# A change to a kernel

A Trainium2 kernel in Tile for eight cores. Each change is traced through the code before it is run; then its result is given, and at the end why.

## The inputs

From the reference program:

~~~python
D_MODEL = 1024
BATCH = 1
SEQ = 1024
DEPTH = 2
GRID_W = 64
HEAD_DIM = D_MODEL // 16
GROUP_W = 4 * HEAD_DIM
MIX_WIDTH = 4 * GROUP_W
N_HEADS_A = 4
N_KV_A = 2
GQA_GROUP = N_HEADS_A // N_KV_A
N_HEADS_B = 4
MLA_Q_RANK = 3 * HEAD_DIM
MLA_KV_RANK = 2 * HEAD_DIM
MLA_NOPE = HEAD_DIM
MLA_ROPE = HEAD_DIM // 2
MLA_V = HEAD_DIM
N_HEADS_C = 4
DIFF_QK = HEAD_DIM // 2
DIFF_V = HEAD_DIM
N_HEADS_D = 4
NA_ROWS_MAX = 8
NA_COLS = 16
D_FF = 4 * D_MODEL
Q_BLOCK = 128
ROPE_BASE = 10000.0
EPS = 1e-6
A_COLS = (N_HEADS_A + 2 * N_KV_A) * HEAD_DIM
B_COLS = MLA_Q_RANK + MLA_KV_RANK + MLA_ROPE
C_COLS = 3 * GROUP_W
D_COLS = 3 * GROUP_W
IN_COLS = A_COLS + B_COLS + C_COLS + D_COLS
SPLITS = (A_COLS, A_COLS + B_COLS, A_COLS + B_COLS + C_COLS)
kernel_name = 'hybrid_parallel_heads_encoder'
_drawn_inputs = setup_float32
def setup_float32(seed: int = 0) -> dict:
    key = jax.random.key(0)
    ks = jax.random.split(key, 26)
    L = DEPTH
    def dense(k, fan_in, fan_out):
        return jax.random.normal(k, (L, fan_in, fan_out), jnp.float32) * fan_in ** -0.5
    def gain(k, dim):
        return 1.0 + 0.02 * jax.random.normal(k, (L, dim), jnp.float32)
    def small(k, shape, sc):
        return sc * jax.random.normal(k, shape, jnp.float32)
    return {
        'x': jax.random.normal(ks[0], (BATCH, SEQ, D_MODEL), jnp.float32),
        'norm_mix_pre': gain(ks[1], D_MODEL),
        'norm_mix_post': gain(ks[2], D_MODEL),
        'norm_mlp_pre': gain(ks[3], D_MODEL),
        'norm_mlp_post': gain(ks[4], D_MODEL),
        'w_in': dense(ks[5], D_MODEL, IN_COLS),
        'a_q_norm': gain(ks[6], HEAD_DIM),
        'a_k_norm': gain(ks[7], HEAD_DIM),
        'b_cq_norm': gain(ks[8], MLA_Q_RANK),
        'b_ckv_norm': gain(ks[9], MLA_KV_RANK),
        'b_w_uq': dense(ks[10], MLA_Q_RANK, N_HEADS_B * (MLA_NOPE + MLA_ROPE)),
        'b_w_ukv': dense(ks[11], MLA_KV_RANK, N_HEADS_B * (MLA_NOPE + MLA_V)),
        'c_lambda_q1': small(ks[12], (L, DIFF_QK), 0.1),
        'c_lambda_k1': small(ks[13], (L, DIFF_QK), 0.1),
        'c_lambda_q2': small(ks[14], (L, DIFF_QK), 0.1),
        'c_lambda_k2': small(ks[15], (L, DIFF_QK), 0.1),
        'd_rel_bias': small(ks[16], (L, N_HEADS_D, 2 * NA_ROWS_MAX - 1, 2 * NA_COLS - 1), 0.1),
        'g_out_a': gain(ks[17], GROUP_W),
        'g_out_b': gain(ks[18], GROUP_W),
        'g_out_c': gain(ks[19], DIFF_V),
        'g_out_d': gain(ks[20], GROUP_W),
        'w_out': dense(ks[21], MIX_WIDTH, D_MODEL),
        'w_up': dense(ks[22], D_MODEL, D_FF),
        'w_down': dense(ks[23], D_FF, D_MODEL),
    }
def setup_float32(seed=0):
    import zlib
    import numpy as np
    out = dict(_drawn_inputs(seed))
    spreads = {}
    factors = {'norm_mix_post': 2.98,
     'norm_mlp_pre': 3.546,
     'norm_mlp_post': 3.646,
     'a_q_norm': 7.639,
     'a_k_norm': 7.103,
     'b_cq_norm': 8.0,
     'b_ckv_norm': 3.879,
     'c_lambda_q2': 3.657,
     'c_lambda_k2': 2.975,
     'g_out_a': 5.992,
     'g_out_b': 6.314,
     'g_out_c': 8.0,
     'g_out_d': 6.119}
    for name, (base, spread) in spreads.items():
        noise = np.random.default_rng([zlib.crc32(name.encode()), seed]).standard_normal(out[name].shape)
        drawn = base * np.exp(spread * noise) if base else spread * noise
        out[name] = __import__('jax').numpy.asarray(drawn.astype(out[name].dtype))
    for name, factor in factors.items():
        out[name] = (out[name] * factor).astype(out[name].dtype)
    return out
def setup_inputs():
    return {k: jnp.asarray(v).astype(jnp.bfloat16) for k, v in setup_float32(0).items()}
~~~

## The kernel

This version passes the check below. Parts that the changes do not touch are left out, as marked.

~~~python
import math
from contextlib import ExitStack
import numpy as np
import ml_dtypes
import concourse.bass as bass
from concourse import mybir
from concourse.libnrt import PhysicalAddress, get_dma_mask_from_physical, logical_to_physical_core_id
dt = mybir.dt
AF = mybir.ActivationFunctionType
AL = mybir.AluOpType
AX = mybir.AxisListType.X
BF = dt.bfloat16
HF = dt.float16
F32 = dt.float32
L = 2
EPS = 1e-6
NEG = -30000.0
NARM = 256
FLOOR = 1.0e-25
LIMIT = 1536
PVLAG = 2
def phys(logical, parity):
    return logical_to_physical_core_id(logical, parity, trn_type="TRN2")
ALL8 = [list(range(8))]
def input_shard_spec():
    return {
        "x": (None, ("core_a", "core_b", "hbm"), None),
        "w_up": (None, None, ("core_b", "hbm")),
        "w_down": (None, ("core_b", "hbm"), None),
    }
def _tables():
    b16 = ml_dtypes.bfloat16
    t = np.arange(1024)
    inv = 10000.0 ** (-np.arange(0, 32, 2, dtype=np.float32) / 32)
    inv = inv.astype(np.float32)
    def cs(pos):
        a = pos.astype(np.float32)[:, None] * inv[None, :]
        return np.cos(a).astype(np.float32), np.sin(a).astype(np.float32)
    cr, sr = cs(t // 64)
    cc, sc = cs(t % 64)
# ... lines 41 to 71 left out
    for p in range(8):
        sb = min(max(p - 2, 0), 3)
        for qr in range(128):
# ... lines 75 to 80 left out
            m[lo:lo + 8, c0:c0 + 16] = 0.0
    return dict(rope=rope, aq=aq.reshape(32, 512).astype(np.float16), ak=akx.reshape(256, 4096).astype(np.float16),
                sq=sq.astype(np.float16), mask=mask.reshape(1024, 640).astype(b16),
                zero=np.zeros((136, 128), b16))
def kernel(tc, ins, outs):
    nc = tc.nc
    tb = {k: nc.inline_tensor(v, name="tbl_" + k) for k, v in _tables().items()}
    with ExitStack() as es:
        cp = es.enter_context(tc.tile_pool(name="const", bufs=1))
        wp = es.enter_context(tc.tile_pool(name="wts", bufs=12))
        gp = es.enter_context(tc.tile_pool(name="gat", bufs=1))
        ap_ = es.enter_context(tc.tile_pool(name="act", bufs=1))
        sp = es.enter_context(tc.tile_pool(name="small", bufs=2))
        pp = es.enter_context(tc.tile_pool(name="psum", bufs=1, space=bass.MemoryType.PSUM))
        dp = es.enter_context(tc.tile_pool(name="dram", bufs=1, space=bass.MemoryType.DRAM))
        _body(tc, nc, ins, outs, tb, cp, wp, gp, ap_, sp, pp, dp)
def _body(tc, nc, ins, outs, tb, cp, wp, gp, ap_, sp, pp, dp):
    P = 128
    pid = nc.sync.partition_id()
    pidg = nc.gpsimd.partition_id()
    sbg = nc.gpsimd.snap((0x33321000 >> (pidg * 4)) & 3, min_val=0, max_val=3)
    zrow = nc.sync.snap(((0x01222234 >> (pid * 4)) & 7) * 2, min_val=0, max_val=8)
    def SP(shape, dtype, name):
        big = math.prod(shape[1:]) * (4 if dtype == F32 else 2) >= 768
        return sp.tile(shape, dtype, name=name, tag={"tC0": "axn", "tC1": "at1", "oc": "at2", "ocsq": "asq"}.get(name, name), bufs=1 if big else 2)
    shared_ps = {}
    PS = lambda tag, name: shared_ps[tag] if tag in shared_ps else pp.tile([P, 512], F32, tag=tag, bufs={"S": 3, "T": 3, "V": 2}[tag], name=name)
    nc.scalar.preload_act_table_set("natural_log_exp_and_others")
    x = ap_.tile([P, 1024], F32, name="xres")
    xb = ap_.tile([P, 1024], BF, tag="yt", bufs=2, name="xb")
    nc.sync.dma_start(out=xb[:], in_=ins["x"][0])
    R1 = cp.tile([16, 128], BF, name="R1")
    nc.scalar.dma_start(out=R1[:], in_=ins["norm_mix_pre"].rearrange("l (k p) -> (l k) p", p=P))
    idt = cp.tile([P, 128], HF, name="idt")
    nc.scalar.dma_start(out=idt[:], in_=tb["sq"][:, 0:128])
    sqt = cp.tile([P, 640], HF, name="sqt")
    ident, J, bdiag = idt[:], sqt[:, 0:128], sqt[:, 128:640]
    R1b = cp.tile([6, 128], BF, name="R1b")
    nc.vector.memset(R1b[:], 0.0)
    G1 = cp.tile([P, 32], F32, name="G1")
    G1b = cp.tile([P, 8], F32, name="G1b")
    G2 = cp.tile([P, 32], F32, name="G2")
    epst = cp.tile([P, 1], F32, name="epst")
    nc.vector.memset(epst[:], EPS)
    last = []
    def after(ins_, dep):
        tc.add_manual_dep(ins_.ins, dep.ins.name, mybir.DependencyInfo(mybir.DependencyClass.Sync, mybir.DependencyReason.DATA), reason="order")
    def wdma(out, in_, dep=None):
        ins_ = nc.sync.dma_start(out=out, in_=in_)
        if dep is not None:
            after(ins_, dep)
        if len(last) >= 3:
            tc.add_manual_dep(ins_.ins, last[-3].ins.name,
                              mybir.DependencyInfo(mybir.DependencyClass.Sync, mybir.DependencyReason.DATA),
                              reason="throttle")
        last.append(ins_)
    def load_win(l, lo, hi, dep=None):
        w = hi - lo
        t = wp.tile([P, 8, w], BF, tag="w", name="w_in_c")
        wdma(t[:], ins["w_in"][l].rearrange("(k p) n -> p k n", p=P)[:, :, lo:hi], dep)
        return t
    def load_win_all(l, between=None, part=None, c=None, dep=None):
        c = {} if c is None else c
        for nm, lo, hi in (("ck", 1120, 1376), ("cv", 1376, 1632), ("b", 512, 864), ("akv", 256, 512),
                           ("cq", 864, 1120), ("dk", 1888, 2144), ("dv", 2144, 2400),
                           ("aq", 0, 256), ("dq", 1632, 1888))[slice(None) if part is None else part]:
            if nm == "b":
                c[nm] = []
                for kh in range(2):
                    t = wp.tile([P, 4, 352], BF, tag="w", name="w_in_c")
                    wdma(t[:], ins["w_in"][l].rearrange("(k p) n -> p k n", p=P)[:, 4 * kh:4 * kh + 4, lo:hi])
                    c[nm].append(t)
            else:
                c[nm] = load_win(l, lo, hi, dep)
# ... lines 155 to 158 left out
    W = [dict(), dict()]
    def pb(nme, n):
        a_ = ins[nme][0:1, 0:1]
        return bass.AP(a_.tensor, a_.offset, [[0, P], [n, L], [1, n]])
    rope = cp.tile([P, 256], F32, name="rope")
    wuq = cp.tile([P, L, 2, 384], BF, name="wuq")
    wukv = cp.tile([P, L, 512], BF, name="wukv")
    gag = cp.tile([P, L, 2, 64], BF, name="gag")
    lamv = cp.tile([P, L, 4, 32], BF, name="lamv")
    mask = cp.tile([P, 640], BF, name="mask")
    R2 = cp.tile([32, 128], BF, name="R2")
    nc.vector.memset(R2[:], 0.0)
    gpost = cp.tile([P, L, 2, 1024], BF, name="gpost")
    hin = [gp.tile([P, 8, 128], HF, name="hin%d" % i) for i in range(3)]
    pin = [gp.tile([P, 1024], HF, name="pin%d" % i) for i in range(3)]
    id16 = cp.tile([P, 128], HF, name="id16")
    nc.scalar.mul(id16[:], ident, 16.0)
    KA = gp.tile([P, 8, 2, 128], HF, name="KA")
    KB = gp.tile([P, 8, 4, 128], HF, name="KB")
    KC = gp.tile([P, 8, 4, 128], HF, name="KC")
    KD = gp.tile([64, 8, 4, 128], HF, name="KD")
    KDw = gp.tile([P, 5, 4, 128], HF, name="KDw")
    VA = gp.tile([P, 8, 130], HF, name="VA")
    VB = gp.tile([P, 8, 262], HF, name="VB")
    VC = gp.tile([P, 8, 262], HF, name="VC")
    VD = gp.tile([P, 8, 260], HF, name="VD")
    VDw = gp.tile([P, 5, 260], HF, name="VDw")
    KAo = gp.tile([64, 2, 128], HF, name="KAo")
    KBo = gp.tile([96, 4, 128], HF, name="KBo")
    KCo = gp.tile([P, 4, 128], HF, name="KCo")
    KDo = gp.tile([64, 4, 128], HF, name="KDo")
    VAo = gp.tile([P, 2, 65], HF, name="VAo")
    VBx = gp.tile([P, 262], HF, name="VBx")
    VBo = VBx[:, 0:260].rearrange("p (h d) -> p h d", d=65)
    VCx = gp.tile([P, 262], HF, name="VCx")
    VCo = VCx[:, 0:260].rearrange("p (h d) -> p h d", d=65)
    VDo = gp.tile([P, 4, 65], HF, name="VDo")
    for t in (VAo, VBx, VCx, VDo):
        nc.gpsimd.memset(t[:], 1.0)
    sel = cp.tile([P, 4], BF, name="sel")
# ... lines 199 to 201 left out
    sel2 = cp.tile([P, 2], BF, name="sel2")
# ... lines 203 to 205 left out
    relb = cp.tile([60, L, 31], BF, name="relb")
    ones1 = cp.tile([P, 1], BF, name="ones1")
    nc.vector.memset(ones1[:], 1.0)
    onesr = cp.tile([1, P], BF, name="onesr")
    nc.vector.memset(onesr[:], 1.0)
    nc.vector.memset(KCo[:], 0.0)
    QA = gp.tile([P, 4, 128], HF, name="QA")
    QB = gp.tile([P, 4, 128], HF, name="QB")
    QC = gp.tile([P, 4, 2, 128], HF, name="QC")
    QD = gp.tile([P, 4, 128], HF, name="QD")
# ... lines 216 to 221 left out
    nmX = {"A": cp.tile([P, 4, 65], HF, name="nmXA"), "D": cp.tile([P, 4, 65], HF, name="nmXD"),
           "B": cp.tile([P, 4, 97], HF, name="nmXB"), "C0": cp.tile([P, 2, 97], HF, name="nmXC0"),
           "C1": cp.tile([P, 2, 97], HF, name="nmXC1")}
    for t in nmX.values():
        nc.gpsimd.memset(t[:], 0.0)
    Z = [dp.tile([4, 34, 128], BF, name="Z%d" % l) for l in range(L)]
    Bq = [cp.tile([P, 4, 640], BF, name="Bq%d" % l) for l in range(L)]
    def bias_zero(l):
        nc.sync.dma_start(out=Z[l][:].rearrange("h r (a c) -> (h r a) c", c=128), in_=tb["zero"][:, :])
    def bias_table(l):
        nc.sync.dma_start(out=Z[l][:, 2:17, 48:79], in_=ins["d_rel_bias"][l])
    def load_bias(l):
        for h in range(4):
            for b in range(2):
                base = Z[l][h, bass.ds(zrow + b, 10), 0:64]
                src = bass.AP(base.tensor, base.offset, [[1, 64], [128, 10], [1, 64]])
                nc.sync.dma_start(out=Bq[l][64 * b:64 * b + 64, h].rearrange("p (t k) -> p t k", k=64), in_=src)
# ... lines 239 to 276 left out
    x16 = ap_.tile([P, 1024], HF, tag="xn", bufs=1, name="x16")
    nc.gpsimd.tensor_copy(x16[:], xb[:])
    tabA = cp.tile([P, L, 2, 2, 64], F32, name="tabA")
    def make_tabA(l):
        for i in (1, 0):
            g = gag[:, l, i]
            sc_ = 0.125 if i == 0 else 1.0
            nc.gpsimd.tensor_tensor(tabA[:, l, i, 0], rope[:, 0:64], g, AL.mult)
            gv = g.rearrange("p (a b c) -> p a b c", a=2, b=2)
            rv = rope[:, 64:128].rearrange("p (a b c) -> p a b c", a=2, b=2)
            ov = tabA[:, l, i, 1].rearrange("p (a b c) -> p a b c", a=2, b=2)
            for b in range(2):
                nc.gpsimd.tensor_tensor(ov[:, :, b], rv[:, :, b], gv[:, :, 1 - b], AL.mult)
            if i == 0:
                nc.gpsimd.tensor_scalar(tabA[:, l, i], tabA[:, l, i], sc_, None, AL.mult)
    lam = cp.tile([P, L], F32, name="lam")
    def make_lam(l):
        pr = SP([P, 2, 32], F32, name="pr")
        lv = lamv[:, l].rearrange("p (a b) d -> p a b d", b=2)
        nc.vector.tensor_mul(pr[:], lv[:, :, 0], lv[:, :, 1])
        s2 = SP([P, 2], F32, name="s2")
        nc.vector.reduce_sum(s2[:], pr[:], axis=AX)
        e2 = SP([P, 2], F32, name="e2")
        nc.scalar.activation(e2[:], s2[:], AF.Exp)
        li = 0.8 - 0.6 * math.exp(-0.3 * l)
        nc.vector.scalar_tensor_tensor(lam[:, l:l + 1], e2[:, 0:1], li, e2[:, 1:2], AL.add, AL.subtract)
    def cols(R, G, n):
        pt = PS("T", "cols")
        nc.tensor.matmul(pt[:, 0:n], lhsT=R[:], rhs=ident[0:n, 0:n], start=True, stop=True)
        nc.vector.tensor_copy(G[:, 0:n], pt[:, 0:n])
    cols(R1, G1, 16)
    def out_gains():
        cols(R2, G2, 32)
        for i in range(L):
            li = 0.8 - 0.6 * math.exp(-0.3 * i)
            nc.vector.tensor_scalar(G2[:, 28 + i:29 + i], G2[:, 28 + i:29 + i], 1.0 - li, None, AL.mult)
    def gather(l, key):
        return {"A": G2[:, 16 + 2 * l:18 + 2 * l], "B": G2[:, 20 + 2 * l:22 + 2 * l],
                "D": G2[:, 24 + 2 * l:26 + 2 * l], "C": G2[:, 28 + l:29 + l]}[key]
    def rstd(ms, n):
        t = sp.tile([P, 8], F32, name="rt", bufs=4)
        nc.scalar.activation(t[:, 0:n], ms, AF.Ln, bias=epst[:, 0:1])
        r = sp.tile([P, 8], F32, name="rr", bufs=4)
        nc.scalar.activation(r[:, 0:n], t[:, 0:n], AF.Exp, scale=-0.5)
        return r
    def ln_exp(src, bias=0.0, scale=1.0):
        t = sp.tile([P, 8], F32, name="rt", bufs=4)
        nc.scalar.activation(t[:, 0:1], src, AF.Ln, bias=bias, scale=scale)
        r = sp.tile([P, 8], F32, name="rr", bufs=4)
        nc.scalar.activation(r[:, 0:1], t[:, 0:1], AF.Exp, scale=-0.5)
        return r[:, 0:1]
    def diag(*r):
        d_ = sp.tile([P, 128], HF, name="dg", tag="dg", bufs=3)
        nc.vector.tensor_scalar(d_[:], ident, r[0], r[1] if len(r) > 1 else None, AL.mult, *([AL.mult] if len(r) > 1 else []))
        return d_
    def to_hT(srcs, gain):
        hT = ap_.tile([P, 8, 128], HF, tag="hT", bufs=2, name="hT")
# ... lines 334 to 346 left out
    ms = cp.tile([P, 1], F32, name="ms")
    def first_norm():
        sq_ = ap_.tile([P, 1024], BF, tag="po", bufs=2, name="sqx")
        ss = SP([P, 1], F32, name="ssx")
        nc.scalar.activation(sq_[:], xb[:], AF.Square, scale=1.0 / 32, accum_out=ss[:])
        nc.gpsimd.tensor_scalar(ms[:], ss[:], EPS, None, AL.add)
        return to_hT([(xb, diag(ln_exp(ss[:], epst[:, 0:1])))], G1[:, 0:8])
    def scale_y(ys, g, late=None):
        ss = SP([P, 3], F32, name="ssy")
        t = ap_.tile([P, 1024], BF, tag="yt", bufs=2, name="t")
# ... lines 357 to 371 left out
    def add_norm(ys, g, gain, late=None):
        t, r = scale_y(ys, g, late)
        bc = SP([P, 3], F32, name="bc")
        jk = [ap_.tile([P, 1024], BF, tag="po", bufs=2, name="jk") for _ in range(2)]
# ... lines 376 to 381 left out
        dt_ = sp.tile([P, 128], HF, name="dg", tag="dg", bufs=3)
# ... lines 383 to 390 left out
        return hT
    def warm(n, pin=False):
        ps = PS("T", "warm")
        for _ in range(n):
            i_ = nc.tensor.matmul(ps[:], lhsT=ident, rhs=sqt[:, 128:640], start=True, stop=True, skip_group_check=True)
            if pin:
                tc.keep_in_program_order(i_)
    junk = ap_.tile([P, 512], BF, name="junk")
    junkv = ap_.tile([P, 256], BF, name="junkv")
    def transpose2(src, gain, dst, ks, d=None):
        ps = PS("T", "tp")
        for i, k in enumerate(ks):
            nc.tensor.matmul(ps[:, 128 * i:128 * i + 128], lhsT=src[:, 128 * k:128 * k + 128], rhs=ident if d is None else d, start=True, stop=True)
        n = len(ks)
        nc.vector.tensor_tensor(dst[:, ks[0]:ks[0] + n], ps[:, 0:128 * n].rearrange("p (k f) -> p k f", f=128),
                                gain.rearrange("p (k o) -> p k o", o=1).to_broadcast([P, n, 128]), AL.mult)
    for l in range(L):
        with tc.collective(replica_groups=ALL8, shared_outs=[KA[0:64], KB[0:96], KC[0:32], KC[64:96], KD[:], VA[:], VB[:], VC[:], VD[:]], sems=9) as cc:
# ... lines 409 to 416 left out
            def bcast(key, out, in_):
                s = sems.pop(0)
                pat = "R p h f -> S p R h f" if len(in_.shape) == 3 else "R p f -> S p R f"
                inc = cc.remote_dma_broadcast_einops(out, in_, remote_sem=s, repeat=pat)
                waits.setdefault(key, []).append((s, inc, out))
            def arrive(key):
                for s, inc, o in waits[key]:
                    cc.wait_inc(s, inc, acquire=[o])
            def projT(w, ncol):
                ps = PS("S", "pT")
                for j in range(ncol // 128):
                    for k in range(8):
                        nc.tensor.matmul(ps[:, 128 * j:128 * j + 128], lhsT=w[:, k, 128 * j:128 * j + 128], rhs=hT[:, k], start=(k == 0), stop=(k == 7))
                return ps
            def proj(w, ncol, tag):
                ps = PS(tag, "pj")
                for k in range(8):
                    rhs = w[k // 4][:, k % 4, 0:ncol] if isinstance(w, list) else w[:, k, 0:ncol]
                    nc.tensor.matmul(ps[:, 0:ncol], lhsT=hT[:, k], rhs=rhs, start=(k == 0), stop=(k == 7))
                return ps
            def vcopy(vo, ps, lo, n):
                return nc.scalar.copy(vo[:, :, 0:64], ps[:, lo:lo + 64 * n].rearrange("p (h d) -> p h d", d=64))
            def c_scatter(dst, ps, scale):
                for g in range(4):
                    m = g % 2
                    o = dst[64 * m:64 * m + 32].rearrange("p (j g) f -> p j g f", g=2)[:, :, g // 2]
                    i = ps[32 * g:32 * g + 32, 0:256].rearrange("p (j f) -> p j f", f=128)
                    nc.scalar.mul(o, i, scale)
            def d_scatter(dst, ps, scale):
                for g in range(2):
                    o = dst[0:64].rearrange("p (j g) f -> p j g f", g=2)[:, :, g]
                    i = ps[64 * g:64 * g + 64, 0:256].rearrange("p (j f) -> p j f", f=128)
                    if g % 2 == 0:
                        nc.scalar.mul(o, i, scale)
                    else:
                        nc.vector.tensor_scalar(o, i, scale, None, AL.mult)
            def cq_scatter(ps, scale):
                for g in range(4):
                    m = g % 2
                    o = QC[64 * m:64 * m + 32, :, m].rearrange("p (j g) f -> p j g f", g=2)[:, :, g // 2]
                    i = ps[32 * g:32 * g + 32, 0:256].rearrange("p (j f) -> p j f", f=128)
                    nc.scalar.mul(o, i, scale)
# ... lines 459 to 480 left out
            osb = ap_.tile([P, 1024], HF, tag="osb", bufs=1, name="osb")
            mT = ap_.tile([P, 8, 128], HF, tag="mT", bufs=1, name="mT")
            ys = []
            def mm(o, a, b, start):
                nc.tensor.matmul(o, lhsT=a, rhs=b, start=start, stop=True, skip_group_check=True)
            class GroupC:
                key = "C"
                def __init__(self, g, fast):
                    self.g, self.fast = g, fast
                def fin(self):
                    pvv = self.pvb[:, 0:260].rearrange("p (h m d) -> p h m d", h=2, m=2)
                    rs = SP([P, 2, 2], F32, name="rsC")
                    if self.fast:
                        nc.vector.tensor_scalar(good[:, 4 * self.g:4 * self.g + 4], self.pvb[:, 64:260:65], FLOOR, None, AL.is_ge)
                    nc.vector.tensor_scalar(rs[:], pvv[:, :, :, 64], 1.0e-30, None, AL.max)
                    nc.vector.reciprocal(rs[:], rs[:])
                    nc.vector.tensor_scalar(rs[:, :, 1], rs[:, :, 1], lam[:, l:l + 1], None, AL.mult)
                    t_ = SP([P, 2, 2, 64], F32, name="tC0")
                    nc.vector.tensor_tensor(t_[:], pvv[:, :, :, 0:64], rs[:].rearrange("p h (m o) -> p h m o", o=1).to_broadcast([P, 2, 2, 64]), AL.mult)
                    oc = SP([P, 2, 64], F32, name="ocC")
                    nc.gpsimd.tensor_tensor(oc[:], t_[:, :, 0], t_[:, :, 1], AL.subtract)
                    self.oc = oc
                def fin2(self):
                    oc = self.oc
                    ss = SP([P, 2], F32, name="ssC")
                    for h in range(2):
                        nc.vector.scalar_tensor_tensor(junkv[:, 0:64], oc[:, h], 1.0 / 64, oc[:, h], AL.mult, AL.mult, accum_out=ss[:, h:h + 1])
                    r = rstd(ss[:], 2)
                    o = osb[:, 512 + 128 * self.g:640 + 128 * self.g].rearrange("p (h d) -> p h d", d=64)
                    nc.vector.tensor_tensor(o, oc[:], r[:, 0:2].rearrange("p (h o) -> p h o", o=1).to_broadcast([P, 2, 64]), AL.mult)
                def finT(self):
                    transpose2(osb, gather(l, "C"), mT, [4 + self.g])
            class GroupH:
                def __init__(self, key, off, fast=False):
                    self.key, self.off, self.fast, self.d = key, off, fast, None
                def fin(self):
                    pvv = self.pvb[:, 0:260].rearrange("p (h d) -> p h d", d=65)
                    rs = SP([P, 4], F32, name="rsF")
                    if self.key == "D":
                        if self.fast:
                            nc.vector.tensor_scalar(good[:, 8:12], pvv[:, :, 64], FLOOR, None, AL.is_ge)
                        nc.vector.tensor_scalar(rs[:], pvv[:, :, 64], 1.0e-30, None, AL.max)
                        nc.vector.reciprocal(rs[:], rs[:])
                    else:
                        nc.vector.reciprocal(rs[:], pvv[:, :, 64])
                    o = osb[:, self.off:self.off + 256]
                    nc.vector.tensor_tensor(o.rearrange("p (h d) -> p h d", d=64), pvv[:, :, 0:64], rs[:].rearrange("p (h o) -> p h o", o=1).to_broadcast([P, 4, 64]), AL.mult)
                    self.o = o
                def fin2(self):
                    o = self.o
                    ss = SP([P, 1], F32, name="ssF")
                    nc.vector.scalar_tensor_tensor(junkv[:, 0:256], o, 1.0 / 256, o, AL.mult, AL.mult, accum_out=ss[:])
                    self.r = rstd(ss[:], 1)[:, 0:1]
                    self.d = None if self.key == "A" else diag(self.r)
                def finT(self):
                    k = self.off // 128
                    transpose2(osb, gather(l, self.key), mT, [k, k + 1], self.d and self.d[:])
            def c_own(g, ps):
                bd = bdiag[:, 256 * g:256 * g + 256].rearrange("p (h o f) -> p h o f", h=2, o=1)
                mm(ps[:].rearrange("p (h m f) -> p h m f", h=2, m=2), ident, bd.to_broadcast([P, 2, 2, 128]), True)
            def parts_C(g, fast):
                grp, out = GroupC(g, fast), []
                mx = SP([P, 2, 2, 3], F32, name="mxC")
                nmt = nmX["C%d" % g]
                def S_own(ps):
                    c_own(g, ps)
                    for i in range(4):
                        mm(ps[:, 128 * i:128 * i + 128], QC[:, 2 * g + i // 2, i % 2], KCo[:, 2 * g + i // 2], False)
                    nc.vector.tensor_reduce(mx[:, :, :, 0:1], ps[:].rearrange("p (h m f) -> p h m f", h=2, m=2), AX, AL.max)
                def T_own(st):
                    c_own(g, st)
                    for h in range(2):
                        mm(st[:, 256 * h:256 * h + 256], KCo[:, 2 * g + h], QC[:, 2 * g + h], False)
                for h in range(2):
                    hh = 2 * g + h
                    def S(ps, m, c, h=h, hh=hh):
                        mm(ps[:], QC[:, hh, m], KC[:, 4 * c:4 * c + 4, hh], True)
                        nc.vector.reduce_max(mx[:, h, m, 1 + c:2 + c], ps[:], axis=AX)
                    def nm(h=h):
                        nc.vector.tensor_reduce(nmt[:, h, 32:97:64], mx[:, h], AX, AL.max, negate=True)
                    def nmT(h=h, hh=hh):
                        pt = PS("T", "nmT")
                        mm(pt[0:97, 0:128], nmt[:, h], ident, True)
                        nc.scalar.copy(QC[32:33, hh, 0], pt[32:33, 0:128])
                        nc.vector.tensor_copy(QC[96:97, hh, 1], pt[96:97, 0:128])
                    def T(st, kp, hh=hh):
                        for j in range(2):
                            mm(st[:, 256 * j:256 * j + 256], KC[:, 2 * kp + j, hh], QC[:, hh], True)
                    Ss = [lambda ps, m=m, c=c, S=S: S(ps, m, c) for m in range(2) for c in range(2)]
                    Ts = [(lambda st, kp=kp, T=T: T(st, kp),
                           [(2 * h + i % 2, VC[:, 2 * kp + i // 2, 65 * hh:65 * hh + 65]) for i in range(4)]) for kp in range(4)]
                    if h == 0:
                        Ss = [S_own] + Ss
                    else:
                        Ts.append((T_own, [(i, VCo[:, 2 * g + i // 2]) for i in range(4)]))
                    out.append(dict(grp=grp, S=Ss, T=Ts, nm=nm, nmT=nmT, first=None, last=h == 1, start=h == 0))
                return out
            def parts_AB(key, K, Vt, Q, row, hk, off):
                grp, out = GroupH(key, off), []
                nmt = nmX[key]
                for half_ in range(2):
                    h0 = 2 * half_
                    mx = SP([P, 2, 2], F32, name="mxA")
                    def S(ps, h, c, h0=h0, mx=mx):
                        mm(ps[:], Q[:, h0 + h], K[:, 4 * c:4 * c + 4, (h0 + h) // hk], True)
                        nc.vector.reduce_max(mx[:, h, c:c + 1], ps[:], axis=AX)
                    def nm(h0=h0, mx=mx):
                        nc.vector.tensor_reduce(nmt[:, h0:h0 + 2, row:row + 1], mx[:], AX, AL.max, negate=True)
                    def nmT(h0=h0):
                        pt = PS("T", "nmT")
                        for i in range(2):
                            mm(pt[0:row + 1, 128 * i:128 * i + 128], nmt[:, h0 + i], ident, True)
                        nc.scalar.copy(Q[row:row + 1, h0:h0 + 2], pt[row:row + 1, 0:256].rearrange("p (h f) -> p h f", h=2))
                    def T(st, kp, h0=h0):
                        for j in range(2):
                            for h in range(0, 2, hk):
                                mm(st[:, 256 * j + 128 * h:256 * j + 128 * (h + hk)], K[:, 2 * kp + j, (h0 + h) // hk], Q[:, h0 + h:h0 + h + hk], True)
                    Ss = [lambda ps, h=h, c=c, S=S: S(ps, h, c) for h in range(2) for c in range(2)]
                    Ts = []
                    for kp in range(4):
                        V = []
                        for i in range(4):
                            hv = (h0 + i % 2) // hk
                            V.append((h0 + i % 2, Vt[:, 2 * kp + i // 2, 65 * hv:65 * hv + 65]))
                        Ts.append((lambda st, kp=kp, T=T: T(st, kp), V))
                    out.append(dict(grp=grp, S=Ss, T=Ts, nm=nm, nmT=nmT, first=(lambda: arrive(key)) if half_ == 0 else None, last=half_ == 1, start=half_ == 0))
                return out
            def part_D(fast):
                mx = SP([P, 4, 5], F32, name="mxD")
                def first():
                    arrive("D")
                    nc.gpsimd.dma_start(out=KDw[0:64], in_=KD[:, bass.ds(sbg, 5)])
                    nc.gpsimd.dma_start(out=VDw[:], in_=VD[:, bass.ds(sbg, 5)])
                def S(ps, u):
                    mm(ps[:].rearrange("p (h f) -> p h f", h=4), J, Bq[l][:, :, 128 * u:128 * u + 128], True)
                    for h in range(4):
                        mm(ps[:, 128 * h:128 * h + 128], QD[:, h], KDw[:, u, h], False)
                    nc.vector.tensor_reduce(mx[:, :, u:u + 1], ps[:].rearrange("p (h f) -> p h f", h=4), AX, AL.max)
                def nm():
                    nc.vector.tensor_reduce(nmX["D"][:, :, 64:65], mx[:], AX, AL.max, negate=True)
                def nmT():
                    pt = PS("T", "nmT")
                    for i in range(4):
                        mm(pt[0:65, 128 * i:128 * i + 128], nmX["D"][:, i], ident, True)
                    nc.vector.tensor_copy(QD[64:65].rearrange("p h f -> p (h f)"), pt[64:65, :])
                def T(st, u):
                    for h in range(4):
                        mm(st[:, 128 * h:128 * h + 128], Bq[l][:, h, 128 * u:128 * u + 128], J, h == 0)
                        mm(st[:, 128 * h:128 * h + 128], KDw[:, u, h], QD[:, h], False)
                return [dict(grp=GroupH("D", 768, fast), S=[lambda ps, u=u: S(ps, u) for u in range(5)],
                             T=[(lambda st, u=u: T(st, u), [(i, VDw[:, u, 65 * i:65 * i + 65]) for i in range(4)]) for u in range(5)],
                             nm=nm, nmT=nmT, first=first, last=True, start=True)]
            def w_out(ys, ks):
                for n in range(2):
                    for k in ks:
                        mm(ys[n][:], mT[:, k], wout[k // 2][:, k % 2, 512 * n:512 * n + 512], k in (0, 4))
            late = []
            def unit(p, u, fast):
                st = PS("T", "st")
                PT = ap_.tile([P, 4, 128], BF if fast else HF, tag="PT", bufs=4, name="PT")
                p["T"][u][0](st)
                nc.scalar.activation(PT[:].rearrange("p h f -> p (h f)"), st[:], AF.Exp, bias=negs[p["grp"].key == "D"][:, 0:1] if fast else 0.0)
                return PT
            def pv_unit(p, u, PT):
                g = p["grp"]
                if u == 0 and p["start"]:
                    g.pvb = PS("V", "pv")
                for i, (col, V) in enumerate(p["T"][u][1]):
                    mm(g.pvb[:, 65 * col:65 * col + 65], PT[:, i], V, u == 0 and p["start"] and i == 0)
            good = SP([P, 12], BF, name="good")
            flag = SP([1, 1], dt.int32, name="flag")
            def set_flag():
                gs = PS("T", "gs")
                mm(gs[0:1, 0:12], ones1[:], good[:], True)
                fl = SP([1, 1], F32, name="flf")
                nc.vector.reduce_sum(fl[:], gs[0:1, 0:12], axis=AX)
                nc.vector.tensor_copy(flag[:], fl[:])
            def attention():
                pC = parts_C(0, True) + parts_C(1, True)
                pB = parts_AB("B", KB, VB, QB, 96, 1, 256)
                pA = parts_AB("A", KA, VA, QA, 64, 2, 0)
                pD = part_D(True)
                Tu = [(p, u) for p in pC + pB + pD + pA for u in range(len(p["T"]))]
                N = len(Tu)
                extra, PTs = {}, {}
                at = lambda k, f: extra.setdefault(k, []).append(f)
                slots = iter(list(range(8, 16)) + [17, 19, 21, 23, 25, 26, 27, 28])
                for p in pB + pA:
                    if p["first"]:
                        at(6 if p in pB else 10, p["first"])
                    for S in p["S"]:
                        k = next(slots)
                        at(k, lambda S=S: S(PS("S", "s")))
                    at(k, p["nm"])
                    at(k + 3, p["nmT"])
                at(7, pD[0]["first"])
                at(13, lambda: qd_norm(kqs[1][:, 1:2], 64.0 / 256))
                at(15, lambda: bound(1, VB, 1.03 * 16, True))
                at(21, lambda: spread(1))
                at(37, set_flag)
                if l == 0:
                    at(10, out_gains)
                for k in range(N + PVLAG):
                    if k < N:
                        p, u = Tu[k]
                        PTs[k] = unit(p, u, p in pC)
                    j = k - PVLAG
                    if j >= 0:
                        p, u = Tu[j]
                        pv_unit(p, u, PTs.pop(j))
                        if p["last"] and u == len(p["T"]) - 1:
                            g = p["grp"]
                            g.fin()
                            if g.key != "A":
                                at(k + 2, g.fin2)
                                at(k + (5 if g.key == "D" else 8), g.finT)
                    for f in extra.pop(k, []):
                        f()
                    if k == N - 3:
                        ys.extend(PS("S", "y") for _ in range(2))
                        w_out(ys, (4, 5))
                    yield
                assert not extra
                w_out(ys, (2, 3))
                g.finT()
                g.fin2()
                w_out(ys, (6, 7))
                ev = [ap_.tile([P, 512], F32, tag="po", bufs=2, name="ev") for _ in range(2)]
                yd = [PS("T", "yd") for _ in range(2)]
                late.extend([yd, ev, g.r])
                save_y()
                w_out(yd, (0, 1))
            def save_y():
                for i in range(2):
                    nc.scalar.copy(late[1][i][:], ys[i][:])
            def true_max():
                one = {t: PS(t, "one") for t in "ST"}
                shared_ps.update(one)
                for p in parts_C(0, False) + parts_C(1, False) + part_D(False):
                    for S in p["S"]:
                        S(PS("S", "s"))
                    p["nm"]()
                    p["nmT"]()
                    for u in range(len(p["T"])):
                        pv_unit(p, u, unit(p, u, False))
                    if p["last"]:
                        p["grp"].fin()
                        p["grp"].fin2()
                        p["grp"].finT()
                for ks in ((4, 5), (2, 3), (6, 7)):
                    w_out(ys, ks)
                save_y()
                shared_ps.clear()
                nc.vector.memset(QD[64:65], 0.0)
                nc.vector.memset(QC[32:33, :, 0], 0.0)
                nc.vector.memset(QC[96:97, :, 1], 0.0)
            order_stack = ExitStack()
            order_stack.enter_context(tc.manual_schedule(engines={mybir.EngineType.PE}))
            att, last_kv, wout = None, None, []
            def step(n=1):
                for _ in range(n):
                    next(att)
            def norms(ps, scale, name, sl=sel, n=4):
                sq_ = ap_.tile([P, 8, 128], BF, tag="po", bufs=2, name=name)
                nc.scalar.activation(sq_[:, 0:2].rearrange("p j f -> p (j f)"), ps[:, 0:256], AF.Square, scale=scale)
                def rest(out, mul):
                    kn = PS("T", "kn")
                    for j in range(2):
                        nc.tensor.matmul(kn[:, n * j:n * j + n], lhsT=sq_[:, j], rhs=sl[:], start=True, stop=True)
                    k2 = SP([P, 1], F32, name="k2")
                    nc.vector.reduce_max(k2[:], kn[:, 0:2 * n], axis=AX)
                    nc.vector.tensor_scalar(out, k2[:], mul, None, AL.mult)
                return rest
            ps = projT(win["ck"], 256)
            c_scatter(KCo, ps, 1.0)
# ... lines 756 to 805 left out
            nc.tensor.matmul(pr_[64:96, 0:128], lhsT=krb[:], rhs=ident, start=True, stop=True)
            nc.scalar.copy(KBo[0:64].rearrange("p h f -> p (h f)"), pk[0:64, :])
            nc.vector.tensor_copy(KBo[64:96], pr_[64:96, 0:128].rearrange("p (o f) -> p o f", o=1).to_broadcast([32, 4, 128]))
            bcast("B", KB[0:96], KBo[:])
# ... lines 810 to 816 left out
            for h in range(2):
                nc.tensor.matmul(pt[0:64, 128 * h:128 * h + 128], lhsT=ko[:, h], rhs=ident, start=True, stop=True)
            nc.scalar.copy(KAo[:].rearrange("p h f -> p (h f)"), pt[0:64, 0:256])
            bcast("A", KA[0:64], KAo[:])
            kqs = [SP([P, 3], BF, name="kq%d" % i) for i in range(2)]
# ... lines 822 to 824 left out
            def bound(w, V, c, rel):
                kq, n = kqs[w], 3 if rel else 2
                nc.vector.reduce_max(kq[:, 0:1], V[:, :, 260], axis=AX)
                if rel:
                    nc.vector.memset(kq[:, 2:3], NEG)
                    nc.vector.reduce_max(kq[0:60, 2:3], relb[:, l], axis=AX)
                pt = PS("T", "kqT")
                for i in range(n):
                    nc.tensor.matmul(pt[0:1, 128 * i:128 * i + 128], lhsT=kq[:, i:i + 1], rhs=ident, start=True, stop=True)
                kq1 = SP([1, 3], F32, name="kq1")
                nc.vector.reduce_max(kq1[:, 0:n], pt[0:1, 0:128 * n].rearrange("p (a f) -> p a f", f=128), axis=AX)
                k_ = SP([1, 1], F32, name="kq2a")
                if rel:
                    nc.vector.tensor_scalar(k_[:], kq1[:, 0:1], -c, kq1[:, 2:3], AL.mult, AL.subtract)
                else:
                    nc.vector.tensor_scalar(k_[:], kq1[:, 0:1], -c, None, AL.mult)
                nc.vector.scalar_tensor_tensor(kq2[w][:], kq1[:, 1:2], -c, k_[:], AL.mult, AL.add)
            def spread(w):
                pt = PS("T", "kqb")
                nc.tensor.matmul(pt[:, 0:1], lhsT=onesr[:], rhs=kq2[w][:], start=True, stop=True)
                nc.vector.tensor_copy(negs[w][:], pt[:, 0:1])
            arrive("C")
            bound(0, VC, 1.03 * 128 * 32.0 ** -0.5, False)
            ps = proj(win["aq"], 256, "V")
            qa = a_rope(ps, 4, 0, "q")
# ... lines 850 to 860 left out
            ps = projT(win["dq"], 256)
            d_scatter(QD, ps, 0.125)
            qd_norm = norms(ps, 0.125, "qsq", sel2, 2)
            pq = PS("T", "pqb")
            nc.tensor.matmul(pq[:, 0:384], lhsT=cqT[:, 0], rhs=wuq[:, l, 0], start=True, stop=False)
            nc.tensor.matmul(pq[:, 0:384], lhsT=cqT[0:64, 1], rhs=wuq[0:64, l, 1], start=False, stop=True)
            qo = SP([P, 4, 96], HF, name="qo")
            pqv = pq[:, 0:384].rearrange("p (h d) -> p h d", d=96)
            nc.scalar.mul(qo[:, :, 0:64], pqv[:, :, 0:64], 96.0 ** -0.5)
            q1 = SP([P, 4, 32], F32, name="q1")
            q2 = SP([P, 4, 32], F32, name="q2")
            bcr = lambda t, n: t.rearrange("p (o d) -> p o d", o=1).to_broadcast([P, 4, n])
            nc.vector.tensor_mul(q1[:], pqv[:, :, 64:96], bcr(rope[:, 128:160], 32))
            nc.vector.tensor_mul(q2[:, :, 0:16], pqv[:, :, 80:96], bcr(rope[:, 160:176], 16))
# ... lines 875 to 878 left out
            for h in range(4):
                nc.tensor.matmul(pt[0:64, 128 * h:128 * h + 128], lhsT=qa[:, h], rhs=ident, start=True, stop=True)
            nc.scalar.copy(QA[0:64].rearrange("p h f -> p (h f)"), pt[0:64, :])
            step(1)
            pt = PS("T", "qbT")
            for h in range(4):
                nc.tensor.matmul(pt[0:96, 128 * h:128 * h + 128], lhsT=qo[:, h], rhs=ident, start=True, stop=True)
            nc.scalar.copy(QB[0:96].rearrange("p h f -> p (h f)"), pt[0:96, :])
            if l == 0:
                nc.gpsimd.memset(KB[96:128], 1.0)
                nc.gpsimd.memset(KA[64:128], 1.0)
                nc.gpsimd.memset(KDw[64:128], 1.0)
            for i in range(4):
                t = wp.tile([P, 2, 1024], BF, tag="w", name="w_out_c")
                wdma(t[:], ins["w_out"][l].rearrange("(k p) n -> p k n", p=P)[:, 2 * i:2 * i + 2], last_kv if i == 0 else None)
                wout.append(t)
            up, dn = [], []
            for c in range(4):
                t = wp.tile([P, 8, 256], BF, tag="w", name="w_up_c")
                wdma(t[:], ins["w_up"][l].rearrange("(k p) n -> p k n", p=P)[:, :, 256 * c:256 * c + 256])
                up.append(t)
            for c in range(4):
                t = wp.tile([P, 2, 1024], BF, tag="w", name="w_dn_c")
                wdma(t[:], ins["w_down"][l].rearrange("(k p) n -> p k n", p=P)[:, 2 * c:2 * c + 2])
                dn.append(t)
            if l == 0:
                nc.sync.dma_start(out=gpost[:, :, 0], in_=pb("norm_mix_post", 1024))
                nc.sync.dma_start(out=gpost[:, :, 1], in_=pb("norm_mlp_post", 1024))
                bias_zero(1)
                bias_table(1)
                load_bias(1)
            for h in range(4):
                nc.gpsimd.tensor_tensor(Bq[l][:, h], Bq[l][:, h], mask[:], AL.add)
            for _ in att:
                pass
            fv = nc.values_load(flag[:], min_val=0, max_val=1536)
            order_stack.close()
        with tc.If(fv < LIMIT, preferred_fallthrough_block=False):
            true_max()
        warm(14, True)
        last_layer = l == L - 1
        XO = [KC[:].rearrange("p r h f -> p r (h f)").bitcast(BF), KB[:].rearrange("p r h f -> p r (h f)").bitcast(BF)]
        so = [t[:] for t in hin + pin] + ([KC[:], KB[:]] if last_layer else [])
        with tc.collective(replica_groups=ALL8, shared_outs=so, sems=8 if last_layer else 6, alternate_barrier_sems=True) as cc:
            hs, psm = cc.sems[0:3], cc.sems[3:6]
            hT = add_norm(ys, gpost[:, l, 0], G2[:, 8 * l:8 * l + 8], late)
            def send(items):
                for arm in tc.SwitchCoreId([mybir.EngineType.Pool], n=NARM):
                    base = arm.logical - arm.logical % 8
                    for peer, o, i, sem in items(arm.logical % 8):
                        ps_, pd_ = (phys(base + r, arm.node_id_4 & 1) for r in (arm.logical % 8, peer))
                        to = PhysicalAddress.from_phys(pd_)
                        cc.remote_dma(o, i, remote_sem=sem, pid=to.pnc, routing_id=to.rid, dma_engine_mask=get_dma_mask_from_physical(ps_, pd_))
            send(lambda r: [(r ^ s_, hin[s_ - 1][:], hT[:], hs[s_ - 1]) for s_ in (1, 2, 3)])
            if not last_layer:
                W[l + 1]["in"] = load_win_all(l + 1, part=slice(0, 3))
            fT = ap_.tile([P, 8, 4, 128], BF, tag="fT", bufs=1, name="fT")
            for s_ in range(4):
# ... lines 937 to 939 left out
                for g in range(2):
# ... lines 941 to 945 left out
                    rl = ap_.tile([P, 4, 128], HF, tag="rl", bufs=2, name="rl")
                    nc.scalar.activation(rl[:].rearrange("p j f -> p (j f)"), ps[:], AF.Relu)
                    nc.vector.tensor_mul(fT[:, 4 * g:4 * g + 4, s_], rl[:], rl[:])
            for s_ in (1, 2, 3, 0):
                ys = [PS("ST"[s_ % 2], "y") for _ in range(2)]
                for n in range(2):
                    for k in range(8):
                        nc.tensor.matmul(ys[n][:], lhsT=fT[:, k, s_], rhs=dn[k // 2][:, k % 2, 512 * n:512 * n + 512], start=(k == 0), stop=(k == 7 and s_ > 0), skip_group_check=True)
                    if s_:
                        if n == 0:
                            po = ap_.tile([P, 1024], HF, tag="po", bufs=2, name="po")
                            nc.scalar.mul(po[:, 0:512], ys[0][:], 1.0 / 16)
                        else:
                            last_po = nc.vector.tensor_scalar(po[:, 512:1024], ys[1][:], 1.0 / 16, None, AL.mult)
                            send(lambda r: [(r ^ s_, pin[s_ - 1][:], po[:], psm[s_ - 1])])
            for n in range(2):
                for t in (1, 2, 3):
                    if n == 0:
                        cc.wait_inc(psm[t - 1], 16, acquire=[pin[t - 1][:]])
                    nc.tensor.matmul(ys[n][:], lhsT=id16[:], rhs=pin[t - 1][:, 512 * n:512 * n + 512], start=False, stop=(t == 3), skip_group_check=True)
            if not last_layer:
                load_win_all(l + 1, part=slice(3, None), c=W[l + 1]["in"], dep=last_po)
                warm(12, True)
                pending = (ys, gpost[:, l, 1])
            if last_layer:
                ov = outs[0][0].rearrange("(r p) f -> p r f", p=P)
                xo = ap_.tile([P, 1024], BF, tag="xn", bufs=1, name="xo")
                t, r = scale_y(ys, gpost[:, l, 1])
                for i in range(2):
                    h = slice(512 * i, 512 * i + 512)
                    last_x = nc.vector.scalar_tensor_tensor(xo[:, h], t[:, h], r, x[:, h], AL.mult, AL.add)
                XV = XO
                for arm in tc.SwitchCoreId([mybir.EngineType.Pool], n=NARM):
                    rank = arm.logical % 8
                    at = [phys(arm.logical - rank + r, arm.node_id_4 & 1) for r in range(8)]
                    mask_ = get_dma_mask_from_physical(at[rank], at[0])
                    to = PhysicalAddress.from_phys(at[0])
                    for i in range(2):
                        cc.remote_dma(XV[i][:, rank], xo[:, 512 * i:512 * i + 512], remote_sem=cc.sems[6 + i], pid=to.pnc, routing_id=to.rid, dma_engine_mask=mask_)
                    if rank == 0:
                        for i in range(2):
                            inc = sum(bin(get_dma_mask_from_physical(a_, at[0])).count("1") for a_ in at)
                            cc.wait_inc(cc.sems[6 + i], inc, acquire=[XO[i]])
                for i in range(2):
# ... lines 990 to 992 left out
~~~

## The check

Each version is built for the chip and then run in the instruction-level simulator with its race detector on. The run must end, and the outputs must be finite and agree with the reference within bounds. A version can fail by a data race, a semaphore race, a deadlock, NaN or inf, wrong values, a read of memory that it has not written, or a refusal by the build. The simulator fills memory that was never written with NaN and refuses most reads of bytes that still belong to an earlier tile. Tile gives a tile its slot at its first write; tiles of one tag take their slots in the order in which the code first writes them, while other ready work may be reordered; a deadlock over slots is found when the kernel is built.

## Change 1, to the kernel above

~~~diff
--- before.py
+++ after.py
@@ -17,7 +17,7 @@
 NEG = -30000.0
 NARM = 256
 FLOOR = 1.0e-25
-LIMIT = 1536
+FORCE = 0
 PVLAG = 2
 def phys(logical, parity):
     return logical_to_physical_core_id(logical, parity, trn_type="TRN2")
@@ -635,9 +635,11 @@
                     for k in ks:
                         mm(ys[n][:], mT[:, k], wout[k // 2][:, k % 2, 512 * n:512 * n + 512], k in (0, 4))
             late = []
-            def unit(p, u, fast):
+            def PTt(fast):
+                return ap_.tile([P, 4, 128], BF if fast else HF, tag="PT", bufs=4, name="PT")
+            def unit(p, u, fast, PT=None):
                 st = PS("T", "st")
-                PT = ap_.tile([P, 4, 128], BF if fast else HF, tag="PT", bufs=4, name="PT")
+                PT = PT or PTt(fast)
                 p["T"][u][0](st)
                 nc.scalar.activation(PT[:].rearrange("p h f -> p (h f)"), st[:], AF.Exp, bias=negs[p["grp"].key == "D"][:, 0:1] if fast else 0.0)
                 return PT
@@ -648,13 +650,40 @@
                 for i, (col, V) in enumerate(p["T"][u][1]):
                     mm(g.pvb[:, 65 * col:65 * col + 65], PT[:, i], V, u == 0 and p["start"] and i == 0)
             good = SP([P, 12], BF, name="good")
-            flag = SP([1, 1], dt.int32, name="flag")
-            def set_flag():
+            flags = [SP([1, 1], dt.int32, name="flag%d" % i) for i in range(2)]
+            span = [(0, 8), (8, 12)]
+            def set_flag(w):
+                a, b = span[w]
                 gs = PS("T", "gs")
-                mm(gs[0:1, 0:12], ones1[:], good[:], True)
+                mm(gs[0:1, 0:b - a], ones1[:], good[:, a:b], True)
                 fl = SP([1, 1], F32, name="flf")
-                nc.vector.reduce_sum(fl[:], gs[0:1, 0:12], axis=AX)
-                nc.vector.tensor_copy(flag[:], fl[:])
+                nc.vector.reduce_sum(fl[:], gs[0:1, 0:b - a], axis=AX)
+                nc.vector.tensor_copy(flags[w][:], fl[:])
+            fvs = {}
+            def load_flag(w):
+                fvs[w] = nc.values_load(flags[w][:], min_val=0, max_val=128 * (span[w][1] - span[w][0]))
+            def redo(w, parts):
+                with tc.If(fvs[w] < 128 * (span[w][1] - span[w][0]) + FORCE, preferred_fallthrough_block=False):
+                    one = {t: PS(t, "one") for t in "ST"}
+                    shared_ps.update(one)
+                    PT = PTt(False)
+                    for p in parts(False):
+                        for S in p["S"]:
+                            S(PS("S", "s"))
+                        p["nm"]()
+                        p["nmT"]()
+                        for u in range(len(p["T"])):
+                            pv_unit(p, u, unit(p, u, False, PT))
+                        if p["last"]:
+                            p["grp"].fin()
+                            p["grp"].fin2()
+                            p["grp"].finT()
+                    shared_ps.clear()
+                    if w:
+                        nc.vector.memset(QD[64:65], 0.0)
+                    else:
+                        nc.vector.memset(QC[32:33, :, 0], 0.0)
+                        nc.vector.memset(QC[96:97, :, 1], 0.0)
             def attention():
                 pC = parts_C(0, True) + parts_C(1, True)
                 pB = parts_AB("B", KB, VB, QB, 96, 1, 256)
@@ -677,7 +706,11 @@
                 at(13, lambda: qd_norm(kqs[1][:, 1:2], 64.0 / 256))
                 at(15, lambda: bound(1, VB, 1.03 * 16, True))
                 at(21, lambda: spread(1))
-                at(37, set_flag)
+                at(23, lambda: set_flag(0))
+                at(27, lambda: load_flag(0))
+                at(33, lambda: redo(0, lambda fast: parts_C(0, fast) + parts_C(1, fast)))
+                at(35, lambda: set_flag(1))
+                at(38, lambda: load_flag(1))
                 if l == 0:
                     at(10, out_gains)
                 for k in range(N + PVLAG):
@@ -704,36 +737,14 @@
                 w_out(ys, (2, 3))
                 g.finT()
                 g.fin2()
+                redo(1, part_D)
                 w_out(ys, (6, 7))
                 ev = [ap_.tile([P, 512], F32, tag="po", bufs=2, name="ev") for _ in range(2)]
                 yd = [PS("T", "yd") for _ in range(2)]
+                for i in range(2):
+                    nc.scalar.copy(ev[i][:], ys[i][:])
+                w_out(yd, (0, 1))
                 late.extend([yd, ev, g.r])
-                save_y()
-                w_out(yd, (0, 1))
-            def save_y():
-                for i in range(2):
-                    nc.scalar.copy(late[1][i][:], ys[i][:])
-            def true_max():
-                one = {t: PS(t, "one") for t in "ST"}
-                shared_ps.update(one)
-                for p in parts_C(0, False) + parts_C(1, False) + part_D(False):
-                    for S in p["S"]:
-                        S(PS("S", "s"))
-                    p["nm"]()
-                    p["nmT"]()
-                    for u in range(len(p["T"])):
-                        pv_unit(p, u, unit(p, u, False))
-                    if p["last"]:
-                        p["grp"].fin()
-                        p["grp"].fin2()
-                        p["grp"].finT()
-                for ks in ((4, 5), (2, 3), (6, 7)):
-                    w_out(ys, ks)
-                save_y()
-                shared_ps.clear()
-                nc.vector.memset(QD[64:65], 0.0)
-                nc.vector.memset(QC[32:33, :, 0], 0.0)
-                nc.vector.memset(QC[96:97, :, 1], 0.0)
             order_stack = ExitStack()
             order_stack.enter_context(tc.manual_schedule(engines={mybir.EngineType.PE}))
             att, last_kv, wout = None, None, []
@@ -911,10 +922,7 @@
                 nc.gpsimd.tensor_tensor(Bq[l][:, h], Bq[l][:, h], mask[:], AL.add)
             for _ in att:
                 pass
-            fv = nc.values_load(flag[:], min_val=0, max_val=1536)
             order_stack.close()
-        with tc.If(fv < LIMIT, preferred_fallthrough_block=False):
-            true_max()
         warm(14, True)
         last_layer = l == L - 1
         XO = [KC[:].rearrange("p r h f -> p r (h f)").bitcast(BF), KB[:].rearrange("p r h f -> p r (h f)").bitcast(BF)]
~~~

### Trace

**Step 1. Hunks in order.**
- `LIMIT` goes, `FORCE = 0` comes.
- `unit` gains an optional `PT`; `PTt` makes the tile (tag PT, bufs 4).
- `flag` becomes `flags[0..1]`, [1,1] int32. `set_flag(w)` sums `good[:, 0:8]` or `good[:, 8:12]` through a T bank.
- `load_flag(w)` calls `values_load`. `redo(w, parts)` is a `tc.If` that recomputes C or D; it uses one S, one T, V tiles and one PT.
- `at(37, set_flag)` becomes entries at 23, 27, 33, 35 and 38.
- The tail of `attention` gets `redo(1, part_D)` before `w_out(ys, (6, 7))`. `save_y` is inlined and `late.extend` follows it. `true_max` goes.
- The `values_load` and the `If` after the collective go.

**Step 2. The unit timetable.** Each `parts_C` gives 4 + 5 = 9 units, so C0 is 0..8 and C1 is 9..17. B is 18..25, D 26..30, A 31..38; N = 39. The loop runs k = 0..40 with j = k − 2. `fin` falls at k = 10 (C0), 19 (C1), 27 (B), 32 (D) and 40 (A). C0 has fin2 at 12 and finT at 18; C1 at 21 and 27; B at 29 and 35; D at 34 and 37. The latest extra key is 38, so `assert not extra` holds.

**Step 3. Are the `good` columns written before each sum?** `GroupC.fin` writes columns 0..3 at k = 10 and 4..7 at k = 19; `set_flag(0)` runs at 23. D writes 8..11 at 32, inside `pv_unit`'s branch, and `set_flag(1)` runs at 35. The matmul has lhsT [128,1] and rhs [128,8] or [128,4], both bf16, with output [1,8] or [1,4] in one bank. The sums are at most 1024 and 512, matching `128 * (b - a)` both as `max_val` and as limit. All good means 1024 < 1024 is false, so no redo. The flag is written at 23 and loaded at 27, then 35 and 38: the register load reads bytes already written under the same tile.

**Step 4. Does redo 0 come after the normal C results and before their use?** C1's `finT` at 27 writes `mT[:, 5]`; the redo at 33 overwrites `osb[:, 512:768]` and `mT[:, 4:6]`. The first reader, `w_out(ys, (4, 5))`, is at k == N − 3 = 36. Tile records these as same-tile dependencies. Closed by `if k == N - 3`.

**Step 5. V slots at k = 33.** C0 takes slot 0, C1 slot 1, B slot 0 (C0 read out at 10), D slot 1 (C1 read out at 19). At k = 33 `pv_unit` runs first with j = 31, A's unit 0, so A's `pvb` takes slot 0 (B read out at 27). Then the redo's C0 tile needs a slot: D's `fin` at 32 was its last reader, so slot 1 is free. The redo's C1 tile follows the redo's `grp.fin()` for C0, so slot 1 again. Could this cycle? PE is kept in program order here, but `fin` for C0 on VectorE needs only earlier PE work. A's partial sum lies in another bank, and the redo's start flag clears bits only in its own bank, as the Trainium skill's PSUM page states for `first_mm`; A's later matmuls keep accumulating. No cycle.

**Step 6. S and T banks.** At 33, `ys` does not exist; S's last ordinary use is at slot 28. T's `st` tiles end at their exp. One of each is placed in `shared_ps`, and `shared_ps.clear()` runs before the generator yields, so no outside `PS` call sees them. At redo 1, `ys` holds two of three S banks and `one["S"]` is the third. T has `tp` from `g.finT()`, released by its VectorE read; `yd` comes only after the redo. Capacity holds both times.

**Step 7. PT slots.** At 33, live PTs are those of units 32 and 33 (31 was just popped). The redo adds one, used for every unit, which makes three of four. Each exp after the first must wait for the four `pv` matmuls that read the previous content; that is a write after read on one tile, which Tile orders. The types are HF for PT and HF for V. `PT or PTt(fast)` leaves the ordinary calls unchanged.

**Step 8. Small tiles.** The redo makes two `mxC` (bufs 2) and, serially, `rsC`, `ssC`, `rt`, `rr`. The fast calls' `mx` tiles are never written, so take no slot. `tC0` shares tag `axn` with one buffer; C0's is read by the GpSimd subtract before C1's is written. In redo 1, A's `g.r` stays in `rr` until `add_norm`; D adds one, two of four slots. `dg` has three buffers; earlier B and D diagonals end at 35 and 37. The added flag tiles are a few bytes.

**Step 9. Redo 1's result.** The redo's loop over `parts(False)` never calls `first`, yet `KDw` and `VDw` were filled at k = 7. The redo writes `nmX["D"]`, `QD[64:65]`, `osb[:, 768:1024]` and `mT[:, 6:8]`, all before `w_out(ys, (6, 7))`. `w_out(ys, (4, 5))` started the banks at k = 4; (2, 3) and (6, 7) accumulate once. Since `true_max`'s complete second `w_out` is gone, is any stale product left in `ys`? None: (4, 5) follows redo 0 and (6, 7) follows redo 1; B and A are never redone.

**Step 10. Rows set back.** `QC[32:33, :, 0]`, `QC[96:97, :, 1]` and `QD[64:65]` return to zero inside the branch. The fast C units that read `QC` were all issued by k = 17, fast D by 30. Layer 1 again starts from zero rows.

**Step 11. What went with the removed block?** The `If` stood after the collective; it now stands inside it and inside `manual_schedule` for PE. All `arrive` calls are traced at k ≤ 10, so `KC`, `VC`, `KD` were acquired before either branch and the branches contain no remote wait. No release of `KC` to peers moves earlier: the reads now end within the collective. `send` already branches inside a collective, though on Pool only. Weight DMAs are traced before `for _ in att`, and QB's production precedes k = 8, so they are likely issued ahead of both branches. Whether the builder takes an `If` inside a PE manual schedule is not shown.

**Step 12. The tail.** `ev` is allocated, copied from `ys`, and then `late` gets `[yd, ev, g.r]`; `add_norm` runs later and receives the same three. Neither `true_max` nor `save_y` has a printed caller left, nor `LIMIT` or `fv`.

**Step 13. Weighing.** No traced line gives a stale read, a missing slot or a wrong sum. The riskiest new access is the redo's C accumulator beside A's open one, closed by D's `fin` at k = 32 freeing the second V slot. What stays open is the branch inside the ordered region. The forecast is a pass.

Verdict before the run: it passes the check (chance of passing: 75 in 100).

### Result

The version deadlocked.

~~~text
concourse.bass_interp.DeadlockException: Deadlock detected!
Tile pv_1230 (needed by I-1203, BassTileConditionalBlock from kernel.py::666) is waiting for a slot of tag 'V' of pool 'psum' (bufs=2); only 1 of that tag's slots is held (by pv_1198), but this control-flow block can't start until as many are free as its body uses.
Tile w_in_c_2532 (needed by I-2533, InstDMACopy from kernel.py::129) is waiting for a slot of tag 'w' of pool 'wts' (bufs=12); all of that tag's slots are held by w_dn_c_698, w_dn_c_700, w_dn_c_702, w_dn_c_704, w_out_c_682, w_out_c_684, w_out_c_686, w_out_c_688, w_up_c_690, w_up_c_692, w_up_c_694, w_up_c_696.
If the tiles on a line above must be live at the same time, raise bufs= for their tag or give some of them another tag.
Core 0, ins I-1439, InstMatmult from kernel.py::485 deadlocked waiting for instruction I-1224, InstMatmult from kernel.py::485 to start in instruction I-1439
Core 0, ins I-1439, InstMatmult from kernel.py::485 deadlocked waiting for instruction I-1203, BassTileConditionalBlock from kernel.py::666 to start in instruction I-1439
Core 0, ins I-1440, InstMatmult from kernel.py::485 deadlocked waiting for instruction I-1224, InstMatmult from kernel.py::485 to start in instruction I-1440
Core 0, ins I-1441, InstActivation from kernel.py::644 deadlocked waiting for instruction I-1439, InstMatmult from kernel.py::485 to complete in instruction I-1441
Core 0, ins I-1441, InstActivation from kernel.py::644 deadlocked waiting for instruction I-1440, InstMatmult from kernel.py::485 to complete in instruction I-1441
Core 0, ins I-1441, InstActivation from kernel.py::644 deadlocked waiting for instruction I-1229, InstActivation from kernel.py::644 to start in instruction I-1441
Core 0, ins I-1443, InstMatmult from kernel.py::485 deadlocked waiting for instruction I-1442,
~~~

## Trying a fix

The message says that block I-1203 cannot start: its body needs tag V, and one of that tag's two slots is held by pv_1198. At k = 33, `pv_unit` first opens A's accumulator for j = 31, which stays live until k = 40; then `at(33, ...)` enters `redo(0, ...)`. Its body makes two V tiles, one for C0 (pv_1230) and one for C1, and the block asks for both before it starts, although they live in turn. Only one is free. I-1439 and later wait behind the block; the w_in_c_2532 line is a consequence. The `redo` call at 33 set it off. The body must use one V tile. Sharing it through `shared_ps`, as S and T are, keeps the timetable; a third V buffer would exceed eight banks. `redo(1, ...)` already needs one.

~~~diff
--- before.py
+++ after.py
@@ -665,5 +665,5 @@
             def redo(w, parts):
                 with tc.If(fvs[w] < 128 * (span[w][1] - span[w][0]) + FORCE, preferred_fallthrough_block=False):
-                    one = {t: PS(t, "one") for t in "ST"}
+                    one = {t: PS(t, "one") for t in "STV"}
                     shared_ps.update(one)
                     PT = PTt(False)
~~~

Each branch now uses one V tile, and D's `fin` at k = 32 leaves one slot free beside A's. C1's first matmul waits for C0's `fin` to read the shared bank, and its start flag clears the old bits before four disjoint column groups are written. S, T and PT also fit at both branches. The remaining risk is another tag whose slots the block counts up front, or a fault in the second branch that this deadlock hid. Chance of passing: 77 in 100.

The patched version passed the check.

The run confirms that the patched version builds and passes; it was not run on a chip. The patch cures the fault for the check and gives up no part of the change: inside redo 0, C1's accumulation follows C0's readout in one bank, while A keeps the other. `redo(1, ...)` gets the same sharing but already made only one V tile. The result does not say whether either branch was taken.

## Why change 1 failed

The rule comes from the message: a control-flow block "can't start until as many are free as its body uses". PE is under `manual_schedule`, so A's remaining matmuls stand behind the block and cannot free A's slot. Before the change, `true_max` made three V tiles (C0, C1 and D) over the tag's two slots, but its `If` followed `for _ in att: pass`, when no V tile was still open (`ys` and `yd` are S and T tiles). That version passed, so the demand is counted in slots and cannot exceed `bufs`.

On a chip. The build stops while the instructions are being ordered, so no program exists and nothing reaches a chip.

The trace in hindsight. Step 5 went wrong. It rightly finds slot 1 free after D's `fin` at 32, but then gives C1 "slot 1 again" and ends "No cycle". It allocated tile by tile inside the branch, without checking that a conditional is placed as one unit which must obtain its slots before it starts. Its own count held the answer: A open in slot 0, one slot free, two V tiles in the body.

The code hinted at the rule. `one = {t: PS(t, "one") for t in "ST"}` and the single `PT = PTt(False)` cut the block's demand for three tags and leave V out.

Step 6 checked S and T only, and step 13 closed the riskiest access with step 5's freed slot, so its claim that no traced line gives "a missing slot" is false too. Step 8 also counted tile by tile, with "serially" for `rsC`, `ssC`, `rt` and `rr` and by read order for the one-buffer `tC0`, though none of these stopped the patched version. Step 11's open question, an `If` under the PE schedule, was not the fault: the patched version keeps it and passed.

To carry over. When a change moves a conditional into a stretch where tiles are still open, compare each tag's free slots at the block's start, together with those that tiles used in the body already hold, with the slots that the whole body uses (at most the tag's `bufs`), not with what is live at any one moment inside it. Do this especially where later instructions of an ordered engine must free the missing slot.
